# A change to a kernel

A Trainium2 kernel in raw Bass. Each change is traced through the code before it is run; then its result is given, and at the end why.

## The inputs

From the reference program:

~~~python
D_MODEL = 1024
BATCH = 1
SEQ = 512
DEPTH = 1
GRID_W = 64
CTX_LEN = 256
RET_HEADS = 4
RET_DK = 128
RET_DV = 128
RET_CHUNK = 128
WIN_HEADS = 8
WIN_KV_HEADS = 2
WIN_HEAD_DIM = 64
WINDOW = 128
WIN_BLOCK = 128
NA_HEADS = 8
NA_HEAD_DIM = 64
NA_ROWS_MAX = 8
NA_COLS = 16
N_EXPERTS = 16
EXPERT_HIDDEN = 1024
CAPACITY_FACTOR = 2
N_BRANCHES = 3
N_MOD = 6
ROPE_BASE = 10000.0
EPS = 1e-6
NEG_INF = -1e30
RET_QK = RET_HEADS * RET_DK
RET_V = RET_HEADS * RET_DV
WIN_Q = WIN_HEADS * WIN_HEAD_DIM
WIN_KV = WIN_KV_HEADS * WIN_HEAD_DIM
NA_W = NA_HEADS * NA_HEAD_DIM
IN_SPLITS = (('q_r', RET_QK), ('k_r', RET_QK), ('v_r', RET_V), ('g_r', RET_V),
             ('q_w', WIN_Q), ('k_w', WIN_KV), ('v_w', WIN_KV),
             ('q_n', NA_W), ('k_n', NA_W), ('v_n', NA_W),
             ('gates', N_BRANCHES * D_MODEL))
IN_COLS = 2 * RET_QK + 2 * RET_V + WIN_Q + 2 * WIN_KV + 3 * NA_W + N_BRANCHES * D_MODEL
KV_NAMES = ('k_r', 'v_r', 'k_w', 'v_w', 'k_n', 'v_n')
def setup_inputs(seed=0):
    out = dict(first_inputs(seed))
    for name, value in second_inputs(seed + 1).items():
        if name != "x":
            out[name + "_2"] = value
    return out
def setup_inputs(seed=0):
    import zlib
    import numpy as np
    out = dict(_drawn_inputs(seed))
    spreads = {}
    factors = {'b_mod': 2.985,
     'g_mix': 7.649,
     'g_ffn': 7.759,
     'ret_gn': 8.0,
     'win_sink': 8.0,
     'na_rpb': 8.0,
     'mla_q_norm_2': 8.0,
     'mla_kv_norm_2': 6.026,
     'gla_af_b_2': 5.416,
     'gla_ab_b_2': 5.725,
     'pool_scale_2': 4.481,
     'gla_af_w2_2': 3.973,
     'gla_ab_w2_2': 3.941,
     'gla_norm_2': 4.794}
    for name, (base, spread) in spreads.items():
        noise = np.random.default_rng([zlib.crc32(name.encode()), seed]).standard_normal(out[name].shape)
        drawn = base * np.exp(spread * noise) if base else spread * noise
        out[name] = jnp.asarray(drawn.astype(out[name].dtype))
    for name, factor in factors.items():
        out[name] = (out[name] * factor).astype(out[name].dtype)
    return out
~~~

## The kernel

This version passes the check below. Parts that the changes do not touch are left out, as marked.

~~~python
import concourse.bass as bass
from concourse import mybir
from contextlib import ExitStack
import numpy as np
P = 128
D = 1024
KT = D // P
CTX, SEQ = 256, 512
TOK = CTX + SEQ
TT = TOK // P
EPS = 1e-6
# ... lines 12 to 18 stand in the diff
B1 = dict(q_r=0, k_r=512, v_r=1024, g_r=1536, q_w=2048, k_w=2560, v_w=2688, q_n=2816, k_n=3328,
          v_n=3840, gates=4352)
# ... lines 21 to 28 left out
def stream_plan():
    def cols(w, lead, name, c0, n):
        return [((name, t), w, lead, None, np.arange(c0 + t * P, c0 + t * P + P)) for t in range(n)]
    def rhs(w, lead, name, c0, n, per=2):
# ... lines 33 to 45 left out
        for b, w, rows in ((0, "w_ret", None), (1, "w_win", win_rows), (2, "w_na", None)):
# ... lines 47 to 52 left out
        for kind in ("exp_gate", "exp_up", "exp_down"):
            for e in (0, 1):
                out += rhs("w_" + kind, (0, 2 * j + e), (kind, j, e), 0, FF, per=1)
    for l in LAYERS:
# ... lines 57 to 61 left out
        small = np.full(P, -1)
# ... lines 63 to 78 left out
        for f in range(0, KT, 2):
            for b, wb in ((0, "w_branch_mla_2"), (1, "w_branch_pool_2"), (2, "w_branch_gla_2")):
                for g in (f, f + 1):
                    c0 = B2["merge"] + b * D + g * P
                    out.append((("gate", l, b, g), w, (l,), None, np.arange(c0, c0 + P)))
# ... lines 84 to 89 stand in the diff
PARAMS = (("bmod", 96), ("gmix", 16), ("gffn", 8), ("gfinal", 8), ("cond", 16), ("cond2", 16),
# ... lines 91 to 98 left out
NPAR = _at
# ... lines 100 to 102 left out
for _n, _c in CONST:
    CCOL[_n] = (_at, _at + _c)
# ... lines 105 to 111 stand in the diff
    put = lambda n, a: c.__setitem__((slice(None), slice(*CCOL[n])), a)
# ... lines 113 to 135 left out
    row, col = (t // 64).astype(f), (t % 64).astype(f)
# ... lines 137 to 157 left out
    return {
# ... lines 159 to 161 left out
        "t_mla": np.concatenate([cm, sm], 1).astype(f),
# ... lines 163 to 170 stand in the diff
    plan = [p[0] for p in stream_plan()]
    rounds = padded_tiles(len(plan)) // (NSLOT * 2)
# ... lines 173 to 181 stand in the diff
        small = sbuf("small", 520)
        psum = ctx.enter_context(nc.psum_tensor("psum", [P, 8 * 512], f32))
        sems = {}
        def sem(name):
            if name not in sems:
                sems[name] = ctx.enter_context(nc.semaphore(name))
            return sems[name]
        psum_free = [sem(f"psum_free{i}") for i in range(3)]
        loaded = [sem(f"weights_loaded{i}") for i in range(NSLOT)]
        psum_full = sem("psum_full")
        group_no = {}
        def cols(*name):
            g = group_no[name]
            return psum[:, (g % 3) * 1024:(g % 3) * 1024 + 1024]
# ... lines 196 to 204 left out
        def split(ap, **kw):
            (k, v), = kw.items()
            return ap.rearrange(f"p ({k} n) -> p {k} n", **kw)
# ... lines 208 to 211 left out
        def tok_view(ap, chunks):
            if chunks is ALL:
                return split(ap, a=2)
            return ap[:, CTX:TOK]
        def wide(col, like):
            return col.to_broadcast([P, like])
        modA = split(small[:, 0:96], a=48)
        gmA = split(small[:, 96:112], a=KT)
# ... lines 220 to 223 left out
        gmB = split(small[:, 200:216], a=KT)
# ... lines 225 to 248 left out
            def next(self, name, n=1):
                self.seen[name] = self.seen.get(name, 0) + n
                return sem(name), self.at(self.seen[name], name)
# ... lines 252 to 254 left out
            def sig(self, name, n=1):
                self.made[name] = self.made.get(name, 0) + n
                self.last = (sem(name), self.made[name], name)
                return sem(name), n
# ... lines 259 to 262 left out
            def own(self):
                s, v, key = self.last
                return s, self.at(v, key)
            def written(self, *name):
                return psum_full, self.at(group_no[name] + 1, "groups")
            def taken(self, *name):
                g = group_no[name]
                return psum_free[g % 3], self.at(g // 3 + 1, "slot")
            def begin(self, it, per):
                self.it, self.per, self.start = it, per, (dict(self.seen), dict(self.made))
# ... lines 273 to 283 left out
        RET = 6144
        rQ, rK = split(area(RET, 2048), a=4), split(area(RET + 2048, 3072), a=4)
        rV = split(area(RET + 5120, 3072), a=TT)
        rSG = split(area(RET + 8192, 2048), a=4)
# ... lines 288 to 296 left out
        WIN = 6144
        wQ = split(area(WIN, 2048), a=4)
        wK, wV = area(WIN + 2048, TOK), split(area(WIN + 2816, TOK), a=TT)
# ... lines 300 to 302 left out
        NA = 6144
        nQ, nK = split(area(NA, 2048), a=4), split(area(NA + 2048, 3072), a=4)
        nV = split(area(NA + 5120, 3072), a=TT)
# ... lines 306 to 315 left out
        nRs = area(ARENA - TOK, TOK)
# ... lines 317 to 333 left out
        YG, YM, YP = (split(area(i * 3072, 3072), a=4) for i in range(3))
        G = 3072
        gQ, gK = split(area(G, 1536), a=2), split(area(G + 1536, 1536), a=2)
        gV = split(area(G + 3072, 3072), a=TT)
        gSM = area(G + 6144, TOK)
# ... lines 339 to 350 left out
        SILU = split(area(G + 20224, 2 * TOK), a=2)
        M = 6144
        mQ, mK = split(area(M, 6144), a=8), split(area(M + 6144, 6144), a=8)
# ... lines 354 to 360 left out
        mSil = split(area(23040, 2 * TOK), a=2)
# ... lines 362 to 371 left out
        def spans(name, qi):
            if name == "win":
                lo, hi = max(qi - 1, 0), min(qi + 1, 3)
# ... lines 375 to 378 left out
# ... lines 379 to 385 stand in the diff
                state["g"] += 1
                if g >= 3:
                    pe.wait_ge(psum_free[g % 3], E.at(g // 3, "slot"))
                return psum[:, (g % 3) * 1024:(g % 3) * 1024 + 1024]
            def mm(o, lhsT, rhs, start, stop):
                return nc.tensor.matmul(o, lhsT, rhs, start=start, stop=stop)
            def flip(o, a):
                return nc.tensor.transpose(o, a, C("ident")[0:a.shape[0], 0:a.shape[0]])
            def refill(ins):
                if state["owed"]:
                    ins.then_inc(sem("weights_used"), state["owed"])
                    state["owed"] = 0
            def weights(*name):
                n = state["tile"]
                assert plan[n] == name, (plan[n], name)
                state["tile"] += 1
                if n % 2 == 0:
                    u = n // 2
                    pe.wait_ge(loaded[u % NSLOT], E.at(16 * (u // NSLOT + 1), "ring"))
                at = (n // 2 % NSLOT) * UNIT + (n % 2) * 1024
                return ring[:, at:at + 1024]
            def done(n=1):
                for _ in range(n):
                    state["ended"] += 1
                    if state["ended"] % 2 == 0:
                        state["owed"] += 1
            def project(name, w, src, nk, chunks, M=P, src0=0):
                ps = group(*name)
                for k in range(nk):
                    for ci, (c0, n) in enumerate(chunks):
                        ins = mm(ps[0:M, ci * 512:ci * 512 + n], w[:, k, 0:M],
                                 src[:, k, c0 - src0:c0 - src0 + n], k == 0, k == nk - 1)
# ... lines 418 to 438 stand in the diff
# ... lines 439 to 516 left out
                            project_tile(("gate", *tags, b, g), ("gate", key, b, g), chunks)
# ... lines 518 to 522 left out
            def w_out(key, tiles, chunks):
                pe.wait_ge(*E.next("merged_ready", KT))
                for f in range(KT):
                    w = split(weights(*tiles(f)), a=KT)
                    project(("out", key, f), w, mMG, KT, chunks)
                    done()
# ... lines 529 to 537 stand in the diff
                pe.wait_ge(*E.taken("q_r", t))
            rotations(("q_r",), C("rot_r"), lambda t: rQ[:, t, :], range(4))
# ... lines 540 to 551 stand in the diff
# ... lines 552 to 569 left out
            for kind in ("mean", "var"):
                for h in range(4):
                    if kind == "mean":
                        pe.wait_ge(*E.taken("rY", h))
                        src = A3[:, h, :]
                    else:
                        pe.wait_ge(*E.next("squares_ready"))
                        src = rSq[:, h, :]
                    ps = group("r" + kind, h)
                    ins = mm(ps[:, 0:SEQ], C("ones"), src, True, True)
                    ins.then_inc(psum_full, 1)
# ... lines 581 to 593 stand in the diff
            rotations(("q_w",), C("rot_w"), lambda t: wQ[:, t, :], range(4))
            pe.wait_ge(*E.taken("k_w"))
# ... lines 596 to 598 left out
            def win_score(ps, t, hh, qi):
                L, tiles = spans("win", qi)
# ... lines 601 to 611 left out
            for t in range(4):
# ... lines 613 to 624 stand in the diff
                k = nK[hh * 64:hh * 64 + 64, t, :]
# ... lines 626 to 634 left out
# ... lines 635 to 641 stand in the diff
                    ins = flip(ps[:, k * P:(k + 1) * P], H3[:, k, CTX + tt * P:CTX + (tt + 1) * P])
                ins.then_inc(psum_full, 1)
# ... lines 644 to 716 left out
            while state["g"] % 3:
                ps = group("pad", state["g"])
                ins = mm(ps[:, 0:2], C("ident"), C("ident")[:, 0:2], True, True)
                ins.then_inc(psum_full, 1)
            assert state["owed"] == 1 and state["tile"] % 2 == 0, state
# ... lines 722 to 728 stand in the diff
            state["g"] += 6 * (turns - 1)
            state["tile"] += 48 * (turns - 1)
            state["ended"] = state["tile"]
# ... lines 732 to 742 left out
            for l in LAYERS:
                own = ALL if l == 0 else IMG
                if l == 0:
# ... lines 746 to 757 stand in the diff
# ... lines 758 to 766 left out
                for d in range(2):
                    for cp in range(3):
                        ps = group("KT", l, d, cp)
                        for i in range(2):
                            for t in range(2):
                                c = 2 * cp + i
# ... lines 773 to 780 stand in the diff
                for d, order in enumerate(SCAN):
                    for c in order[:-1]:
                        ps = group("U", l, d, c)
                        for h in range(4):
                            hp = 64 * (h % 2)
                            at = d * 1536 + c * 256 + (h // 2) * P + hp
# ... lines 787 to 791 left out
                for c in OWN_CHUNKS[l]:
                    QI, QS, KS, AT = gChunk(c % 2)
# ... lines 794 to 820 left out
                    project_tile((("ggate", l), t), ("ggate", l, t), own)
                for t in range(2):
                    project_tile((("mq", l), t), ("mq", l, t), own)
                project_tile((("mkv", l), 0), ("mkv", l), ALL)
# ... lines 825 to 873 left out
                    project_tile((("mgate", l), t), ("mgate", l, t), own)
                for g in range(4):
                    project_tile((("px", l, g), 0), ("px", l, g), own)
                    project_tile((("pgate", l, g), 0), ("pgate", l, g), own)
                w = split(weights("pool_w", l)[:, 0:512], a=4)
                for g in range(4):
# ... lines 880 to 883 left out
                    ins.then_inc(psum_full, 1)
                done()
                pe.wait_ge(*E.next("branches_ready", 4))
# ... lines 887 to 893 stand in the diff
# ... lines 894 to 905 left out
# ... lines 906 to 921 stand in the diff
                pP, pT, _ = pw
                us = units(ATT[name])
                base = unit_base[name]
                def exps(i):
                    t, hh, qi = us[i]
                    L, _ = spans(name, qi)
                    col = (t % 2) * 8 + qi * 2 + hh
# ... lines 929 to 952 left out
            def gates(key, chunks):
                base = E.seen.get("merged_ready", 0)
                for f in range(0, KT, 2):
                    if f:
# ... lines 957 to 962 stand in the diff
            act.wait_ge(*E.next("params_loaded", 16))
            act_(cond.rearrange("p a b -> p (a b)"), Pm("cond"), ACT.Silu).then_inc(*E.sig("cond_ready"))
            act_(cond2.rearrange("p a b -> p (a b)"), Pm("cond2"), ACT.Silu).then_inc(*E.sig("cond2_ready"))
            act_(lt1, Pm("decay"), ACT.Abs).then_inc(*E.sig("act_step"))
            act.wait_ge(*E.own())
            act_(lt2, lt1, ACT.Exp, scale=-1.0).then_inc(*E.sig("act_step"))
            act.wait_ge(*E.own())
# ... lines 970 to 985 stand in the diff
# ... lines 986 to 996 left out
            act_(tick[:, 0:1], C("eps"), ACT.Copy).then_inc(*E.sig("act_stage_done"))
# ... lines 998 to 1017 stand in the diff
            act.wait_ge(*E.next("dve_stage_done"))
            act.wait_ge(*E.next("pool_stage_done"))
            gates(0, IMG)
# ... lines 1021 to 1027 stand in the diff
            act.wait_ge(*E.next("pool_stage_done"))
# ... lines 1029 to 1050 left out
            for l in LAYERS:
                own = ALL if l == 0 else IMG
                view = (lambda a: a) if l == 0 else img
                if l == 0:
                    act.wait_ge(*E.next("ctx2_loaded", 16))
                    act.wait_ge(*E.next("residual_ready", KT))
# ... lines 1057 to 1071 stand in the diff
                        ps = cols("decay", l, d, t)
                        bias = Pm(("afb", "abb")[d] + str(l))[:, t:t + 1]
# ... lines 1074 to 1090 left out
                def chunk_exps(c):
                    QI, QS, KS, _ = gChunk(c % 2)
# ... lines 1093 to 1113 left out
                base = 8 * l
# ... lines 1115 to 1121 stand in the diff
                act.wait_ge(*E.next("pool_stage_done"))
                act_(mKR[64:96, :], gSM[64:96, :], ACT.Copy).then_inc(*E.sig("rope_key_ready"))
                act.wait_ge(*E.next("rope_key_ready"))
                for t in range(2):
                    act.wait_ge(*E.written("mq", l, t))
                    ps = cols("mq", l, t)
                    if t:
                        act.wait_ge(*E.next("squares_used"))
# ... lines 1130 to 1144 stand in the diff
                if l == 0:
                    attention(("mlac", 0), attn_area(MW), before=("mla", 0))
                act.wait_ge(*E.own())
                act_(tick[:, 0:1], C("eps"), ACT.Copy).then_inc(*E.sig("act_stage_done"))
                act.wait_ge(*E.next("dve_stage_done"))
                act.wait_ge(*E.next("pool_stage_done"))
                base = 8 * l + 4
# ... lines 1152 to 1163 stand in the diff
                    if l == 0:
                        act_(pX[:, x0 + 8:x0 + 8 + CTX], ps[:, 0:CTX], ACT.Copy)
                        act_(pX[:, x0 + 280:x0 + 408], ps[:, CTX:384], ACT.Copy)
# ... lines 1167 to 1173 stand in the diff
                    evac(("out", ("l", l), f), tok_view(mOUT[:, f, :], own), own)
# ... lines 1175 to 1178 left out
        def _(dve):
            E = Eng(dve, "dve")
            V = nc.vector
            stt, tt_, ts_ = V.scalar_tensor_tensor, V.tensor_tensor, V.tensor_scalar
            def inverse_std(name, rs, width, chunks, n, mark="var_ready"):
# ... lines 1184 to 1192 left out
                V.reciprocal(r, r).then_inc(*E.sig("dve_step"))
# ... lines 1194 to 1203 stand in the diff
                dve.wait_ge(*E.own())
                p0, p1 = (64, 96) if name[0] == "kr" else (0, x.shape[0])
                tt_(tmp, ps[p0:p1, 0:SEQ], sin, ALU.mult).then_inc(*E.read("rot", *name))
                tt_(x, x, cos, ALU.mult).then_inc(*E.sig("dve_step"))
# ... lines 1208 to 1215 left out
            def attention(name, pw, y, col0, sink=False):
# ... lines 1217 to 1219 left out
                def maxes(i):
                    t, hh, qi = us[i]
                    L, _ = spans(name, qi)
# ... lines 1223 to 1317 left out
                       Pm("gffn").rearrange("p (a b) -> p a b", b=1), ALU.add, ALU.mult).then_inc(*E.sig("dve_step"))
# ... lines 1319 to 1325 stand in the diff
            for t in range(4):
# ... lines 1327 to 1391 left out
            V.memset(tick[:, 1:2], 0.0).then_inc(*E.sig("dve_stage_done"))
# ... lines 1393 to 1398 stand in the diff
                stt(R3[:, f, CTX:TOK], ps[:, 0:SEQ], modA[:, 16 + f, 0:1], R3[:, f, CTX:TOK],
                           ALU.mult, ALU.add).then_inc(*E.read("out", 0, f))
                dve.wait_ge(*E.taken("out", 0, f))
                V.tensor_copy(tick[:, 4:5], R3[:, f, TOK - 1:TOK]).then_inc(*E.sig("residual_ready"))
# ... lines 1403 to 1495 left out
                        V.tensor_copy(tick[:, 4:5], R3[:, f, TOK - 1:TOK]).then_inc(*E.sig("residual_ready"))
# ... lines 1497 to 1500 left out
            for l in LAYERS:
                own = ALL if l == 0 else IMG
                view = (lambda a: a) if l == 0 else (lambda a: a[:, CTX:TOK])
                L = str(l)
# ... lines 1505 to 1508 left out
                if l == 0:
                    dve.wait_ge(*E.next("ctx2_loaded", 16))
# ... lines 1511 to 1517 stand in the diff
                        dve.wait_ge(*E.written("decay", l, d, t))
                        ps = cols("decay", l, d, t)
                        bias = Pm(("afb", "abb")[d] + L)[:, t:t + 1]
# ... lines 1521 to 1564 left out
                def chunk_exponents(c):
                    QI, QS, KS, _ = gChunk(c % 2)
# ... lines 1567 to 1581 left out
                def chunk_products(c):
                    QI, QS, KS, _ = gChunk(c % 2)
# ... lines 1584 to 1681 left out
        def _(pool):
            E = Eng(pool, "pool")
            G_ = nc.gpsimd
            pool.dma_start(par[:, :], dram["params"]).then_inc(sem("params_loaded"), 16)
# ... lines 1686 to 1691 stand in the diff
            pool.dma_start(area(WIN + 3584, 1024), dram["t_win"]).then_inc(sem("win_tables_loaded"), 16)
            pool.dma_start(nMask, dram["t_colmask"]).then_inc(sem("mask_loaded"), 16)
            for h in range(8):
                for half in range(2):
# ... lines 1696 to 1702 stand in the diff
# ... lines 1703 to 1706 left out
# ... lines 1707 to 1727 stand in the diff
                pool.wait_ge(*E.next("dve_stage_done"))
                pool.dma_start(pCnt, dram["t_count"]).then_inc(sem("counts_loaded"), 16)
# ... lines 1730 to 1732 left out
                if l == 1:
                    for b in range(2):
                        ins = G_.memset(pX[:, b * (TOK + 32) + 8:b * (TOK + 32) + 264], 0.0)
# ... lines 1736 to 1742 stand in the diff
                    lo = 0
# ... lines 1744 to 1758 left out
                    for x0, c0, n in segs:
# ... lines 1760 to 1765 stand in the diff
# ... lines 1766 to 1768 left out
        def _(sp):
# ... lines 1770 to 1786 left out
    plan = stream_plan()
    out = np.zeros((padded_tiles(len(plan)), P, 1024), np.float32)
    for i, (name, w, lead, rows, cols) in enumerate(plan):
# ... lines 1790 to 1807 left out
    col = lambda v: v.reshape(-1, P).T
# ... lines 1809 to 1827 left out
def kernel(**inputs):
# ... lines 1829 to 1843 left out
# ... lines 1844 to 1849 stand in the diff
~~~

## The check

Each version is built for the chip and then run in the instruction-level simulator with its race detector on. The run must end, and the outputs must be finite and agree with the reference within bounds. A version can fail by a data race, a semaphore race, a deadlock, NaN or inf, wrong values, a read of memory that it has not written, or a refusal by the build. The simulator fills memory that was never written with NaN and refuses most reads of bytes that still belong to an earlier tile. The race detector takes semaphore waits and drains, with what follows from them, as order. Queue order serves between TensorE's matmuls and transposes, except in the row-tile case below; on another engine it does not order a compute instruction's write after an earlier compute instruction's read, whatever the distance. It also counts as data races, when nothing orders them, two engines on one PSUM bank and 32-partition quadrant, reads included; two matmuls from different row tiles of one tiling mode into one bank and quadrant; and two Pool instructions in which different Q7 cores both read or both write the same 16 partitions, the cores being counted from each operand's start partition. A wait on an engine's compute instruction covers its earlier compute instructions. Most reads of SBUF or PSUM bytes last written under another tensor's name are refused, padding included.

## Change 1, to the kernel above

~~~diff
--- before.py
+++ after.py
@@ -12,7 +12,9 @@
 NE, CAP, FF = 16, 64, 1024
 PAIRS = NE // 2
 UNIT = 2048
-NSLOT = 6
+NSLOT = 4
+SPLIT = {"q_r", "k_r", "v_r", "g_r", "q_w", "k_w", "v_w", "q_n", "k_n", "v_n", "gate", "gq", "gk", "gv",
+         "small", "ggate", "mq", "mkv", "mgate", "px", "pgate"}
 ALL = ((0, 384), (384, 384))
 IMG = ((CTX, SEQ),)
 CLAMP = 1280.0
@@ -84,6 +86,8 @@
                 out.append((("branch", l, b, f), wb, (l,), None, np.arange(f * P, f * P + 2 * P)))
         out += cols("w_out_2", (l,), ("w_out", l), 0, KT)
     return out
+def is_split(name):
+    return (name[0] if isinstance(name[0], str) else name[0][0]) in SPLIT
 def padded_tiles(n):
     per = NSLOT * (UNIT // 1024)
     return -(-n // per) * per
@@ -105,7 +109,7 @@
     _at += _c
 NCONST = _at
 DW = 1408
-ARENA = 53184 - 2 * KT * TOK - NSLOT * UNIT - NPAR - NCONST - 520
+ARENA = 53184 - 2 * KT * TOK - NSLOT * UNIT - 4096 - NPAR - NCONST - 520
 def constants():
     f = np.float32
     c = np.zeros((P, NCONST), f)
@@ -163,8 +167,8 @@
         "t_colmask": colmask.astype(f),
         "t_count": np.broadcast_to(inv_count.reshape(1, -1), (P, 4 * TOK)).astype(f),
     }
-def program(nc, dram, out):
-    f32 = mybir.dt.float32
+def program(nc, dram, scratch, out):
+    f32, f32r = mybir.dt.float32, mybir.dt.float32r
     ACT = mybir.ActivationFunctionType
     ALU = mybir.AluOpType
     AXX = mybir.AxisListType.X
@@ -173,9 +177,15 @@
     with ExitStack() as ctx:
         def sbuf(name, cols):
             return ctx.enter_context(nc.sbuf_tensor(name, [P, cols], f32))
-        R3 = sbuf("residual", KT * TOK)[:, :].rearrange("p (k t) -> p k t", k=KT)
-        H3 = sbuf("hidden", KT * TOK)[:, :].rearrange("p (k t) -> p k t", k=KT)
+        with nc.sbuf_tensor("residual", [P, KT * TOK], f32) as R, nc.sbuf_tensor("hidden", [P, KT * TOK], f32) as H:
+            R3, H3 = (a[:, :].rearrange("p (k t) -> p k t", k=KT) for a in (R, H))
+        Hhi, Hlo = (ctx.enter_context(nc.sbuf_tensor(n, [P, KT * TOK], f32r))[:, :].rearrange("p (k t) -> p k t", k=KT)
+                    for n in ("hidden_high", "hidden_low"))
         ring = sbuf("ring", NSLOT * UNIT)
+        parts = ctx.enter_context(nc.sbuf_tensor("weight_parts", [P, 4096], f32r))[:, :]
+        parts = parts.rearrange("p (s x n) -> p s x n", s=2, x=2)
+        split_tiles = [n for n, name in enumerate(plan) if is_split(name)]
+        split_reader = []
         par = sbuf("params_sb", NPAR)
         con = sbuf("consts_sb", NCONST)
         arena = sbuf("arena", ARENA)
@@ -379,7 +389,7 @@
         @block.tensor
         def _(pe):
             E = Eng(pe, "pe")
-            state = dict(g=0, tile=0, owed=0, ended=0)
+            state = dict(g=0, tile=0, owed=0, ended=0, token=0)
             def group(*name):
                 g = state["g"]
                 group_no[name] = g
@@ -418,21 +428,51 @@
                         if k == 0 and ci == 0:
                             refill(ins)
                 ins.then_inc(psum_full, 1)
-            def project_tile(tile, name, chunks):
-                w = split(weights(*tile), a=KT)
-                project(name, w, H3, KT, chunks)
+            def part_products(hi, lo):
+                return ((hi, Hhi), (hi, Hlo), (lo, Hhi))
+            def weight_parts(*name):
+                weights(*name)
+                i = len(split_reader)
+                assert split_tiles[i] == state["tile"] - 1
+                pe.wait_ge(sem("tile_split"), i + 1)
+                return parts[:, i % 2, 0, :], parts[:, i % 2, 1, :]
+            def project_tile(tile, name, chunks, first=False):
+                hi, lo = weight_parts(*tile)
+                ps = group(*name)
+                for k in range(KT):
+                    if first:
+                        pe.wait_ge(*E.next("hidden_ready"))
+                    for n, (w, h) in enumerate(part_products(split(hi, a=KT), split(lo, a=KT))):
+                        for ci, (c0, cn) in enumerate(chunks):
+                            ins = mm(ps[:, ci * 512:ci * 512 + cn], w[:, k, :], h[:, k, c0:c0 + cn],
+                                     k == 0 and n == 0, k == KT - 1 and n == 2)
+                            if k == 0 and n == 0 and ci == 0:
+                                refill(ins)
+                ins.then_inc(psum_full, 1)
+                split_reader.append((psum_full, state["g"]))
                 done()
-            def project_tokens(tiles, name, src, n=512):
-                ws = [split(weights(*t), a=2) for t in tiles]
-                for t in range(TT):
-                    ps = group(*name, t)
-                    for k in range(KT):
-                        ins = mm(ps[:, 0:n], src[:, k, t * P:(t + 1) * P], ws[k // 2][:, k % 2, :],
-                                 k == 0, k == KT - 1)
-                        if k == 0:
-                            refill(ins)
-                    ins.then_inc(psum_full, 1)
-                done(len(tiles))
+            def project_tokens(tiles, name):
+                ps = [group(*name, p) for p in range(TT // 2)]
+                for i, tile in enumerate(tiles):
+                    hi, lo = weight_parts(*tile)
+                    for j in range(2):
+                        k = 2 * i + j
+                        for t in range(TT):
+                            for n, (w, h) in enumerate(part_products(split(hi, a=2), split(lo, a=2))):
+                                ins = mm(ps[t // 2][:, (t % 2) * 512:(t % 2 + 1) * 512],
+                                         h[:, k, t * P:(t + 1) * P], w[:, j, :],
+                                         k == 0 and n == 0, k == KT - 1 and n == 2)
+                                if j == 0 and t == 0 and n == 0:
+                                    refill(ins)
+                            if k == KT - 1 and t % 2:
+                                ins.then_inc(psum_full, 1)
+                    if i < len(tiles) - 1:
+                        ins.then_inc(sem("token_tile_used"), 1)
+                        state["token"] += 1
+                        split_reader.append((sem("token_tile_used"), state["token"]))
+                    else:
+                        split_reader.append((psum_full, state["g"]))
+                    done()
             def modulation(name, blocks, c):
                 for b in range(blocks):
                     ps = group(name, "row", b)
@@ -529,9 +569,8 @@
             pe.wait_ge(*E.next("cond_ready"))
             modulation("mod1", 6, cond)
             statistics("mix", KT, ALL, nSq)
-            pe.wait_ge(*E.next("hidden_ready", KT))
             for t in range(4):
-                project_tile(("q_r", t), ("q_r", t), IMG)
+                project_tile(("q_r", t), ("q_r", t), IMG, first=t == 0)
             for t in range(4):
                 project_tile(("k_r", t), ("k_r", t), ALL)
             for t in range(4):
@@ -540,12 +579,12 @@
             for t in range(4):
                 pe.wait_ge(*E.taken("k_r", t))
             rotations(("k_r",), C("rot_r"), lambda t: rK[:, t, CTX:TOK], range(4))
-            project_tokens([("v_r", i) for i in range(4)], ("v_r",), H3)
+            project_tokens([("v_r", i) for i in range(4)], ("v_r",))
             for t in range(4):
                 project_tile(("g_r", t), ("g_r", t), IMG)
             pe.wait_ge(*E.next("rotated", 8))
-            for t in range(TT):
-                pe.wait_ge(*E.taken("v_r", t))
+            for p in range(TT // 2):
+                pe.wait_ge(*E.taken("v_r", p))
             def ret_scores(h):
                 for pr in range(3):
                     ps = group("rS", h, pr)
@@ -581,13 +620,15 @@
             for t in range(4):
                 project_tile(("q_w", t), ("q_w", t), IMG)
             project_tile(("k_w", 0), ("k_w",), ALL)
-            w = split(weights("v_w", 0), a=KT)
+            hi, lo = weight_parts("v_w", 0)
             ps = group("v_w")
             for t in range(TT):
                 for k in range(KT):
-                    ins = mm(ps[:, t * P:(t + 1) * P], H3[:, k, t * P:(t + 1) * P], w[:, k, :], k == 0,
-                             k == KT - 1)
+                    for n, (w, h) in enumerate(part_products(split(hi, a=KT), split(lo, a=KT))):
+                        ins = mm(ps[:, t * P:(t + 1) * P], h[:, k, t * P:(t + 1) * P], w[:, k, :],
+                                 k == 0 and n == 0, k == KT - 1 and n == 2)
             ins.then_inc(psum_full, 1)
+            split_reader.append((psum_full, state["g"]))
             done()
             for t in range(4):
                 pe.wait_ge(*E.taken("q_w", t))
@@ -613,12 +654,12 @@
                 project_tile(("q_n", t), ("q_n", t), IMG)
             for t in range(4):
                 project_tile(("k_n", t), ("k_n", t), ALL)
-            project_tokens([("v_n", i) for i in range(4)], ("v_n",), H3)
+            project_tokens([("v_n", i) for i in range(4)], ("v_n",))
             for t in range(4):
                 pe.wait_ge(*E.taken("q_n", t))
                 pe.wait_ge(*E.taken("k_n", t))
-            for t in range(TT):
-                pe.wait_ge(*E.taken("v_n", t))
+            for p in range(TT // 2):
+                pe.wait_ge(*E.taken("v_n", p))
             pe.wait_ge(*E.next("bias_ready", 8))
             def na_score(ps, t, hh, qi):
                 q = nQ[hh * 64:hh * 64 + 64, t, qi * P:(qi + 1) * P]
@@ -635,7 +676,7 @@
             merge(0, IMG, [split(Y, a=4) for Y in (YA, YB, YC)], (), src0=CTX)
             w_out(0, lambda f: ("w_out", f), IMG)
             statistics("ffn", KT, IMG, nSq)
-            pe.wait_ge(*E.next("hidden_ready", KT))
+            pe.wait_ge(*E.next("ffn_hidden_ready", KT))
             for tt in range(4):
                 ps = group("HT", tt)
                 for k in range(KT):
@@ -722,7 +763,7 @@
             assert state["ended"] == state["tile"]
             turns = PAIRS - 1
             with pe.Fori(0, turns) as it:
-                E.begin(it, {"groups": 6, "slot": 2, "ring": 16 * 4, "expert_hidden": 1})
+                E.begin(it, {"groups": 6, "slot": 2, "ring": 16 * 24 // NSLOT, "expert_hidden": 1})
                 pair("loop", 0, it + 1)
                 assert state["owed"] == 1
                 E.end(turns)
@@ -746,12 +787,11 @@
                     pe.wait_ge(*E.next("cond2_ready"))
                 modulation(("mod2", l), 3, cond2)
                 statistics(("pre", l), KT, ALL, nSq)
-                pe.wait_ge(*E.next("hidden_ready", KT))
                 for t in range(2):
-                    project_tile((("gq", l), t), ("gq", l, t), own)
+                    project_tile((("gq", l), t), ("gq", l, t), own, first=t == 0)
                 for t in range(2):
                     project_tile((("gk", l), t), ("gk", l, t), ALL)
-                project_tokens([(("gv", l), i) for i in range(4)], ("gv", l), H3)
+                project_tokens([(("gv", l), i) for i in range(4)], ("gv", l))
                 project_tile(("small", l), ("small", l), ALL)
                 w2 = weights("decay_w2", l)
                 pe.wait_ge(*E.taken("small", l))
@@ -773,8 +813,8 @@
                                 ins = flip(ps[:, (2 * i + t) * P:(2 * i + t + 1) * P],
                                            gT1[:, 2 * d + t, c * P:(c + 1) * P])
                         ins.then_inc(psum_full, 1)
-                for t in range(TT):
-                    pe.wait_ge(*E.taken("gv", l, t))
+                for p in range(TT // 2):
+                    pe.wait_ge(*E.taken("gv", l, p))
                 for d in range(2):
                     for cp in range(3):
                         pe.wait_ge(*E.taken("KT", l, d, cp))
@@ -887,7 +927,7 @@
                 merge(("l", l), own, [YM, YP, YG], (l,))
                 w_out(("l", l), lambda f: (("w_out", l), f), own)
                 statistics(("post", l), KT, own, nSq)
-            assert state["tile"] == len(plan)
+            assert state["tile"] == len(plan) and len(split_reader) == len(split_tiles)
             totals["groups"] = state["g"]
         @block.scalar
         def _(act):
@@ -906,16 +946,36 @@
             def root(rs, need="var_ready"):
                 act.wait_ge(*E.next(need))
                 act_(rs, rs, ACT.Sqrt).then_inc(*E.sig("std_ready"))
-            def shift_in(mod, col, chunks):
+            def high():
+                i = E.made.get("high_written", 0)
+                n = split_tiles[i]
+                act.wait_ge(loaded[n // 2 % NSLOT], 16 * (n // 2 // NSLOT + 1))
+                if i >= 2:
+                    act.wait_ge(*split_reader[i - 2])
+                at = (n // 2 % NSLOT) * UNIT + (n % 2) * 1024
+                act_(parts[:, i % 2, 0, :], ring[:, at:at + 1024], ACT.Copy).then_inc(*E.sig("high_written"))
+            def token_evac(name, dst):
+                for i in range(4):
+                    high()
+                for p in range(TT // 2):
+                    evac((*name, p), dst[:, 2 * p:2 * p + 2, :].rearrange("p a n -> p (a n)"), n=1024)
+            def shift_in(mod, col, chunks, parted=True):
                 for k in range(KT):
                     act.wait_ge(*E.next("scaled_ready"))
                     if chunks is ALL:
                         act_(H3[:, k, 0:CTX], H3[:, k, 0:CTX], ACT.Identity, bias=mod[:, col + k, 1:2])
-                    act_(H3[:, k, CTX:TOK], H3[:, k, CTX:TOK], ACT.Identity, bias=mod[:, col + k, 0:1])\
-                        .then_inc(*E.sig("hidden_ready"))
-            def evac(name, dst, chunks=None, n=None, func=ACT.Copy, parts=(0, P), **kw):
+                    ins = act_(H3[:, k, CTX:TOK], H3[:, k, CTX:TOK], ACT.Identity, bias=mod[:, col + k, 0:1])
+                    if not parted:
+                        ins.then_inc(*E.sig("ffn_hidden_ready"))
+                        continue
+                    ins.then_inc(*E.sig("act_step"))
+                    act.wait_ge(*E.own())
+                    act_(Hhi[:, k, :], H3[:, k, :], ACT.Copy).then_inc(*E.sig("hidden_high"))
+            def evac(name, dst, chunks=None, n=None, func=ACT.Copy, rows=(0, P), ahead=False, **kw):
+                if ahead:
+                    high()
                 act.wait_ge(*E.written(*name))
-                ps = cols(*name)[parts[0]:parts[1], :]
+                ps = cols(*name)[rows[0]:rows[1], :]
                 src = ps[:, 0:n] if chunks is None else bank_view(ps, chunks)
                 act_(dst, src, func, **kw).then_inc(*E.read(*name))
             def attention(name, pw, sink=False, before=None):
@@ -957,6 +1017,8 @@
                         act.wait_ge(*E.upto("merged_ready", base + f))
                     for b in range(3):
                         for g in (f, f + 1):
+                            if (f, b) != (KT - 2, 2):
+                                high()
                             evac(("gate", key, b, g), tok_view(mSG[:, 2 * b + g % 2, :], chunks),
                                  chunks, func=ACT.Sigmoid)
                 act.wait_ge(*E.upto("merged_ready", base + KT))
@@ -970,16 +1032,17 @@
             act_(lt1, lt2, ACT.Ln, bias=1.0).then_inc(*E.sig("decay_ln"))
             act.wait_ge(*E.next("residual_loaded", 16))
             squares(R3, KT, nSq)
+            high()
+            high()
             root(nRs)
             shift_in(modA, 0, ALL)
             for t in range(4):
-                evac(("q_r", t), rQ[:, t, :], IMG)
+                evac(("q_r", t), rQ[:, t, :], IMG, ahead=True)
             for t in range(4):
-                evac(("k_r", t), tok_view(rK[:, t, :], ALL), ALL)
-            for t in range(TT):
-                evac(("v_r", t), rV[:, t, :], n=512)
+                evac(("k_r", t), tok_view(rK[:, t, :], ALL), ALL, ahead=True)
+            token_evac(("v_r",), rV)
             for t in range(4):
-                evac(("g_r", t), rSG[:, t, :], IMG, func=ACT.Silu)
+                evac(("g_r", t), rSG[:, t, :], IMG, func=ACT.Silu, ahead=True)
             for h in range(4):
                 act.wait_ge(*E.next("exponent_ready"))
                 e = rE if h % 2 == 0 else YC[:, 0:DW]
@@ -998,20 +1061,19 @@
             act.wait_ge(*E.next("dve_stage_done"))
             act.wait_ge(*E.next("pool_stage_done"))
             for t in range(4):
-                evac(("q_w", t), wQ[:, t, :], IMG, scale=0.125)
-            evac(("k_w",), tok_view(wK, ALL), ALL)
-            evac(("v_w",), wV.rearrange("p a n -> p (a n)"), n=TOK)
+                evac(("q_w", t), wQ[:, t, :], IMG, scale=0.125, ahead=True)
+            evac(("k_w",), tok_view(wK, ALL), ALL, ahead=True)
+            evac(("v_w",), wV.rearrange("p a n -> p (a n)"), n=TOK, ahead=True)
             attention("win", attn_area(AT1), sink=True)
             act.wait_ge(*E.own())
             act_(tick[:, 0:1], C("eps"), ACT.Copy).then_inc(*E.sig("act_stage_done"))
             act.wait_ge(*E.next("dve_stage_done"))
             act.wait_ge(*E.next("pool_stage_done"))
             for t in range(4):
-                evac(("q_n", t), nQ[:, t, :], IMG, scale=0.125)
+                evac(("q_n", t), nQ[:, t, :], IMG, scale=0.125, ahead=True)
             for t in range(4):
-                evac(("k_n", t), tok_view(nK[:, t, :], ALL), ALL)
-            for t in range(TT):
-                evac(("v_n", t), nV[:, t, :], n=512)
+                evac(("k_n", t), tok_view(nK[:, t, :], ALL), ALL, ahead=True)
+            token_evac(("v_n",), nV)
             attention("na", attn_area(AT2))
             act.wait_ge(*E.own())
             act_(tick[:, 0:1], C("eps"), ACT.Copy).then_inc(*E.sig("act_stage_done"))
@@ -1021,7 +1083,7 @@
             img = lambda a: a[:, CTX:TOK]
             squares(R3, KT, nSq, img, before=lambda k: act.wait_ge(*E.next("residual_ready")))
             root(img(nRs))
-            shift_in(modA, 24, IMG)
+            shift_in(modA, 24, IMG, parted=False)
             act.wait_ge(*E.own())
             act_(tick[:, 0:1], C("eps"), ACT.Copy).then_inc(*E.sig("act_stage_done"))
             act.wait_ge(*E.next("dve_stage_done"))
@@ -1057,15 +1119,17 @@
                     squares(R3, KT, nSq)
                 else:
                     squares(R3, KT, nSq, before=lambda k: act.wait_ge(*E.next("residual_updated")))
+                high()
+                high()
                 root(nRs)
+                act.wait_ge(*E.next("residual_saved", 16))
                 shift_in(modB, 0, ALL)
                 for t in range(2):
-                    evac(("gq", l, t), tok_view(gQ[:, t, :], own), own, scale=0.125)
+                    evac(("gq", l, t), tok_view(gQ[:, t, :], own), own, scale=0.125, ahead=True)
                 for t in range(2):
-                    evac(("gk", l, t), tok_view(gK[:, t, :], ALL), ALL)
-                for t in range(TT):
-                    evac(("gv", l, t), gV[:, t, :], n=512)
-                evac(("small", l), tok_view(gSM, ALL), ALL)
+                    evac(("gk", l, t), tok_view(gK[:, t, :], ALL), ALL, ahead=True)
+                token_evac(("gv", l), gV)
+                evac(("small", l), tok_view(gSM, ALL), ALL, ahead=True)
                 for d in range(2):
                     for t in range(2):
                         act.wait_ge(*E.written("decay", l, d, t))
@@ -1115,7 +1179,7 @@
                 for t in range(4):
                     if t >= 2:
                         act.wait_ge(*E.upto("silu_used", base + t - 1))
-                    evac(("ggate", l, t), tok_view(SILU[:, t % 2, :], own), own, func=ACT.Silu)
+                    evac(("ggate", l, t), tok_view(SILU[:, t % 2, :], own), own, func=ACT.Silu, ahead=True)
                 act.wait_ge(*E.own())
                 act_(tick[:, 0:1], C("eps"), ACT.Copy).then_inc(*E.sig("act_stage_done"))
                 act.wait_ge(*E.next("dve_stage_done"))
@@ -1130,15 +1194,18 @@
                     act_(tok_view(mSq[:, 0, :], own), bank_view(ps, own), ACT.Square)\
                         .then_inc(*E.sig("squares_ready"))
                     evac(("mq", l, t), tok_view(mRaw[:, t, :], own), own)
+                high()
                 root(view(mRs))
                 act.wait_ge(*E.written("mkv", l))
                 ps = cols("mkv", l)
                 act_(tok_view(mSq[:, 0, :], ALL), bank_view(ps, ALL), ACT.Square)\
                     .then_inc(*E.sig("squares_ready"))
                 evac(("mkv", l), tok_view(mKV, ALL), ALL)
+                high()
                 root(mRs)
+                high()
                 for h in range(8):
-                    evac(("uq", l, h), tok_view(mQ[0:96, h, :], own), own, parts=(0, 96), scale=96 ** -0.5)
+                    evac(("uq", l, h), tok_view(mQ[0:96, h, :], own), own, rows=(0, 96), scale=96 ** -0.5)
                 for t in range(TT):
                     evac(("uv", l, t), mV[:, t, :], n=512)
                 attention(("mla", l), attn_area(MW))
@@ -1152,12 +1219,13 @@
                 for t in range(4):
                     if t >= 2:
                         act.wait_ge(*E.upto("silu_used", base + t - 1))
-                    evac(("mgate", l, t), tok_view(mSil[:, t % 2, :], own), own, func=ACT.Silu)
+                    evac(("mgate", l, t), tok_view(mSil[:, t % 2, :], own), own, func=ACT.Silu, ahead=True)
                 act.wait_ge(*E.next("pads_zero"))
                 base = E.seen.get("pooled", 0)
                 for g in range(4):
                     if g >= 2:
                         act.wait_ge(*E.upto("pooled", base + g - 1))
+                    high()
                     act.wait_ge(*E.written("px", l, g))
                     ps = cols("px", l, g)
                     x0 = (g % 2) * (TOK + 32)
@@ -1167,7 +1235,7 @@
                         act_(pX[:, x0 + 408:x0 + 792], ps[:, 512:896], ACT.Copy).then_inc(*E.read("px", l, g))
                     else:
                         act_(pX[:, x0 + 280:x0 + 792], ps[:, 0:SEQ], ACT.Copy).then_inc(*E.read("px", l, g))
-                    evac(("pgate", l, g), tok_view(YP[:, g, :], own), own, func=ACT.Silu)
+                    evac(("pgate", l, g), tok_view(YP[:, g, :], own), own, func=ACT.Silu, ahead=True)
                 act.wait_ge(*E.upto("pooled", base + 4))
                 gates(("l", l), own)
                 for f in range(KT):
@@ -1194,10 +1262,20 @@
                 dve.wait_ge(*E.own())
             def scale_in(gain, chunks):
                 for k in range(KT):
-                    if chunks is ALL:
-                        stt(H3[:, k, 0:CTX], R3[:, k, 0:CTX], gain(k, 1), nRs[:, 0:CTX], ALU.mult, ALU.mult)
                     stt(H3[:, k, CTX:TOK], R3[:, k, CTX:TOK], gain(k, 0), nRs[:, CTX:TOK],
                         ALU.mult, ALU.mult).then_inc(*E.sig("scaled_ready"))
+            def scale_and_part(gain):
+                def low(k):
+                    dve.wait_ge(*E.next("hidden_high"))
+                    tt_(Hlo[:, k, :], H3[:, k, :], Hhi[:, k, :], ALU.subtract).then_inc(*E.sig("hidden_ready"))
+                for k in range(KT):
+                    stt(H3[:, k, 0:CTX], R3[:, k, 0:CTX], gain(k, 1), nRs[:, 0:CTX], ALU.mult, ALU.mult)
+                    stt(H3[:, k, CTX:TOK], R3[:, k, CTX:TOK], gain(k, 0), nRs[:, CTX:TOK],
+                        ALU.mult, ALU.mult).then_inc(*E.sig("scaled_ready"))
+                    if k >= 2:
+                        low(k - 2)
+                low(KT - 2)
+                low(KT - 1)
             def rope(name, x, cos, sin, tmp, mark=True):
                 dve.wait_ge(*E.written("rot", *name))
                 ps = cols("rot", *name)
@@ -1319,7 +1397,7 @@
             dve.wait_ge(*E.own())
             inverse_std("mix", nRs, TOK, ALL, D)
             dve.wait_ge(*E.next("residual_loaded", 16))
-            scale_in(lambda k, c: gmA[:, k, c:c + 1], ALL)
+            scale_and_part(lambda k, c: gmA[:, k, c:c + 1])
             dve.wait_ge(*E.next("ret_tables_loaded", 16))
             for t in range(4):
                 rope(("q_r", t), rQ[:, t, :], rCos, rSin, rTmp[:, 0:512])
@@ -1393,6 +1471,7 @@
             dve.wait_ge(*E.next("act_stage_done"))
             dve.wait_ge(*E.next("pool_stage_done"))
             merge(0, IMG)
+            dve.wait_ge(*E.next("residual_reloaded", 16))
             for f in range(KT):
                 dve.wait_ge(*E.written("out", 0, f))
                 ps = cols("out", 0, f)
@@ -1511,7 +1590,7 @@
                     dve.wait_ge(*E.next("residual_ready", 3 * KT))
                 else:
                     dve.wait_ge(*E.next("residual_updated", KT))
-                scale_in(lambda k, c: gmB[:, k, c:c + 1], ALL)
+                scale_and_part(lambda k, c: gmB[:, k, c:c + 1])
                 for d in range(2):
                     for t in range(2):
                         dve.wait_ge(*E.next("decay_abs"))
@@ -1686,6 +1765,15 @@
             pool.dma_start(con[:, :], dram["consts"]).then_inc(sem("consts_loaded"), 16)
             pool.dma_start(R3, dram["acts"]).then_inc(sem("residual_loaded"), 16)
             pool.dma_start(rTab, dram["t_ret"]).then_inc(sem("ret_tables_loaded"), 16)
+            def low(n=1):
+                for _ in range(n):
+                    i = E.made.get("tile_split", 0)
+                    t = split_tiles[i]
+                    pool.wait_ge(*E.next("high_written"))
+                    at = (t // 2 % NSLOT) * UNIT + (t % 2) * 1024
+                    G_.tensor_tensor(parts[:, i % 2, 1, :], ring[:, at:at + 1024], parts[:, i % 2, 0, :],
+                                     ALU.subtract).then_inc(*E.sig("tile_split"))
+            low(18)
             G_.memset(tick[:, 2:3], 0.0).then_inc(*E.sig("pool_stage_done"))
             pool.wait_ge(*E.next("act_stage_done"))
             pool.wait_ge(*E.next("dve_stage_done"))
@@ -1696,7 +1784,7 @@
                     src = bass.AP(dram["rpb"].tensor, (h * 15 + 1 - half) * 127, [[1, 64], [127, 14], [1, 64]])
                     pool.dma_start(nB[64 * half:64 * half + 64, h, :].rearrange("p (a c) -> p a c", a=14), src)\
                         .then_inc(sem("bias_loaded"), 16)
-            pool.dma_start(R3[:, :, 0:CTX], dram["ctx2"]).then_inc(sem("ctx2_loaded"), 16)
+            low(6)
             pool.wait_ge(*E.next("mask_loaded", 16))
             pool.wait_ge(*E.next("bias_loaded", 16 * 16))
             for h in range(8):
@@ -1707,21 +1795,34 @@
             G_.memset(tick[:, 2:3], 0.0).then_inc(*E.sig("pool_stage_done"))
             pool.wait_ge(*E.next("act_stage_done"))
             pool.wait_ge(*E.next("dve_stage_done"))
+            low(12)
             pool.wait_ge(*E.own())
             G_.memset(tick[:, 2:3], 0.0).then_inc(*E.sig("pool_stage_done"))
             pool.wait_ge(*E.next("act_stage_done"))
             pool.wait_ge(*E.next("dve_stage_done"))
+            low(22)
+            pool.wait_ge(*E.written("gate", 0, 2, KT - 1))
+            pool.dma_start(R3[:, :, CTX:TOK], dram["acts"][:, :, CTX:TOK]).then_inc(sem("residual_reloaded"), 16)
+            pool.dma_start(R3[:, :, 0:CTX], dram["ctx2"]).then_inc(sem("ctx2_loaded"), 16)
             pool.wait_ge(*E.own())
             G_.memset(tick[:, 2:3], 0.0).then_inc(*E.sig("pool_stage_done"))
             pool.wait_ge(*E.next("act_stage_done"))
             pool.wait_ge(*E.next("dve_stage_done"))
             pool.dma_start(eWR, dram["router"]).then_inc(sem("router_loaded"), 16)
             for l in LAYERS:
+                if l == 0:
+                    pool.wait_ge(*E.next("ctx2_loaded", 16))
+                    pool.wait_ge(*E.next("residual_ready", 3 * KT))
+                else:
+                    pool.wait_ge(*E.own())
+                pool.dma_start(scratch, R3).then_inc(sem("residual_saved"), 16)
+                low(15)
                 pool.wait_ge(*E.own())
                 G_.memset(tick[:, 2:3], 0.0).then_inc(*E.sig("pool_stage_done"))
                 pool.wait_ge(*E.next("act_stage_done"))
                 pool.wait_ge(*E.next("dve_stage_done"))
                 pool.dma_start(area(MW, 1024), dram["t_mla"]).then_inc(sem("mla_tables_loaded"), 16)
+                low(3)
                 pool.wait_ge(*E.own())
                 G_.memset(tick[:, 2:3], 0.0).then_inc(*E.sig("pool_stage_done"))
                 pool.wait_ge(*E.next("act_stage_done"))
@@ -1736,7 +1837,9 @@
                 ins.then_inc(*E.sig("pads_zero"))
                 pool.wait_ge(*E.next("pads_zero"))
                 pool.wait_ge(*E.next("counts_loaded", 16))
+                low(4)
                 for g in range(4):
+                    low()
                     pool.wait_ge(*E.taken("px", l, g))
                     u = pX[:, (g % 2) * (TOK + 32):(g % 2 + 1) * (TOK + 32)]
                     a, w = u, TOK + 32
@@ -1760,6 +1863,12 @@
                         ins = G_.tensor_tensor(pO[:, g, c0:c0 + n], pO[:, g, c0:c0 + n], u[:, x0:x0 + n],
                                                ALU.subtract)
                     ins.then_inc(*E.sig("pooled"))
+                    low()
+                low(22)
+                pool.wait_ge(*E.written("gate", ("l", l), 2, KT - 1))
+                pool.wait_ge(*E.next("residual_saved", 16))
+                pool.dma_start(R3, scratch).then_inc(sem("residual_reloaded"), 16)
+                pool.wait_ge(sem("residual_reloaded"), 16 * (l + 2))
                 for k in range(KT):
                     pool.wait_ge(*E.next("update_ready"))
                     v = slice(0, TOK) if l == 0 else slice(CTX, TOK)
@@ -1844,6 +1953,7 @@
     f32 = mybir.dt.float32
     dram = {k[3:]: nc.dram_tensor(k, v.shape, f32, kind="ExternalInput").ap() for k, v in arrays.items()}
     out = nc.dram_tensor("out_x", (P, KT, SEQ), f32, kind="ExternalOutput").ap()
-    program(nc, dram, out)
+    scratch = nc.dram_tensor("saved_residual", (P, KT, TOK), f32, kind="Internal").ap()
+    program(nc, dram, scratch, out)
     got = run_bass_kernel_spmd(nc, [arrays], core_ids=[0]).results[0]["out_x"]
     return got.transpose(1, 0, 2).reshape(D, SEQ).T.reshape(1, SEQ, D)
~~~

### Trace

1. The hunks, in order.
- NSLOT goes 6→4, and `SPLIT`/`is_split` name the tiles to be split. ARENA subtracts 4096 more. `program` takes `scratch`, and f32r appears.
- `residual`/`hidden` are entered and left; `hidden_high`/`hidden_low` (f32r) are then allocated. `parts` holds 2 slots × hi/lo × 1024.
- PE: `weight_parts`, three-product `project_tile`, `project_tokens` with three groups open, `v_w`, and `ffn_hidden_ready`. Loop ring step is 16*24//NSLOT.
- ACT: `high()`, `token_evac`, a split `shift_in`, `evac(rows, ahead)`, and a `residual_saved` wait.
- DVE: `scale_and_part` and a `residual_reloaded` wait.
- Pool: `low(n)`, moved ctx2 load, scratch save and reload. Host: the `saved_residual` DRAM tensor.

2. Space. The ring was 6*2048 = 12288 columns; it is now 4*2048 + 4096 = 12288. ARENA is unchanged, provided the two f32r tensors reuse the 2*6144 columns freed by the `with`. The intended aliasing is Hhi on R3 and Hlo on H3. Released in nested order and requested at equal sizes, they should land there.

3. Is each aliased byte read under the name that last wrote it? For k, DVE reads R3[k] in both `stt` instructions and writes H3[k], then signals `scaled_ready`. ACT shifts H3[k], waits `E.own()`, and copies to Hhi[k], over R3[k]. DVE waits `hidden_high` and writes Hlo[k] = H3[k] - Hhi[k] in place, with identical patterns. All 768 columns are covered, context included. PE reads only Hhi/Hlo in these stages. FFN reads H3 from CTX on, freshly written by `scale_in` and `shift_in(parted=False)`. The names agree.

4. Does ACT's Hhi write race its own earlier square reads of R3? Those squares are signalled to PE, and PE's statistics feed DVE. `root` waits `var_ready`, then `scaled_ready` is waited. That chain orders the write after the reads.

5. R3 restoration. In phase 0, Pool waits `E.written("gate", 0, 2, KT - 1)`, which covers the last Hhi read, then reloads the image columns and ctx2. DVE waits `residual_reloaded` 16 before its residual `stt`. In layer 0, Pool waits ctx2 16 and `residual_ready` 24, then saves. ACT waits `residual_saved` 16 before Hhi. The reload waits for the last gate and for the save, and Pool then waits for 32. Layer 1 saves after `E.own()`, with `residual_updated` the likely last signal; ACT's wait is 32 and the final reload wait is 48. The reload waits are 16*(l+2) exactly. Overwriting scratch in layer 1 follows the completed reload of layer 0. The Trainium skill's DMA page says only the full count of a completion semaphore shows landing, and these are full counts.

6. Counts of high/low. Phase 0, ACT stage 1: 2 + 4 + 4 + 4 + 4 = 18, against `low(18)`. Win: 4+1+1 = 6. Na: 4+4+4 = 12. Gates: 24 minus 2 = 22. Total 58; tiles are 16 + 6 + 12 + 24 = 58. Per layer: 2+2+2+4+1+4 = 15; then 3; then 4; then 8; then 22, making 52. Tiles are gq2, gk2, gv4, small1, ggate4, mq2, mkv1, mgate4, px4, pgate4, gate24 = 52. These match.

7. Slot reuse in `parts`. `high` for i=2 waits `split_reader[0]`, the psum_full value of q_r 0. PE waited `tile_split` 1, so Pool's read of hi 0 is done too. Pool's lo write for i waits `high_written` i+1 and inherits that order. Middle case i=10: it waits `split_reader[8]`, `token_tile_used` 1, on the last matmul of v_r 0. i=13 waits psum_full of the last v_r group. Both hold.

8. Ring reuse. PE no longer reads the ring for split tiles; ACT and Pool do. `weights_used` is raised by a PE matmul after the tile's work, which followed `tile_split`, hence both reads. ACT waits `loaded` itself, and its wait must pass before the next refill of that slot. No wait can be met by the wrong load.

9. Deadlock by looking ahead? At gv, ACT runs four highs before evacuating. The last is ggate 0: with gv 0 at tile n it is n+6, after small and decay_w2. With eight tiles in the ring it needs the unit near n-2 or n-3 released, and that unit is reported by gv 0's first matmul at the latest. For mkv, the highs for mgate 0 and 1 pass over the up-projection tiles. Their number is in lines left out, with slack up to about five; mQ and mV sizes suggest about three. px: g=0 prepares px 1 and pgate 1, Pool's two `low()` calls bracket the pooling, and ACT at g=2 needs `pooled` base+1, already given at g=0. No cycle appears.

10. `project_tokens` PSUM. Three groups are 3*1024 columns, six banks, one bank per t. `start` occurs once per bank (k=0, n=0). The PSUM page says a first matmul clears bits over its bank; no other open group shares that bank. Increments fall at t=1,3,5 of k=7, so group order is kept. `group()` waits for earlier frees: gk or k_n are evacuated by ACT before the token highs, and rotations are freed by DVE. `v_w` shares banks across t but finishes each t before the next starts.

11. Could the first tile's early start let evacuation overwrite nRs or other arena bytes in use? Its psum_full needs k=7, hence `hidden_ready` 8, so all scaling is finished.

12. Loop. 48 tiles are 24 units; 24 mod 4 = 0, so slots repeat, and each slot loads 6 times, 96 per turn. 16*24//4 = 96. No split tile lies in the loop. SP's lines are left out, but `rounds` follows NSLOT.

13. Legality. ACT, DVE and Pool write f32r in SBUF; Pool touches no PSUM; both matmul operands are f32r. Low parts keep the rounding remainder, and three products leave an error near the product of the two low parts. The Trainium skill does not say how finely f32r rounds.

14. Stage signals. Pool's stage signals come later than before, but the highs they depend on precede ACT's own stage signals in every stage. `ffn_hidden_ready` gets 8 increments and 8 are waited.

15. Weighing. No certain fault is found. The riskiest access is Hhi written over R3, closed by `act.wait_ge(*E.next("residual_saved", 16))` and `scaled_ready`; the residue is allocator reuse, f32r handling and the unseen stream spacing. The forecast is a pass.

Verdict before the run: it passes the check (chance of passing: 77 in 100).

### Result

The version deadlocked.

~~~text
DeadlockException: Deadlock detected!
simulate(): machine quiescent with 11 timeline(s) still parked — deadlock:
  Core 0: PL waits for ACT, ACT waits for PE, PE waits for PL.
  The program has branches, so an instruction said to be still to come may never run.
  Core 0: PL is stuck at I-16799 (TensorTensor, kernel.py:1774): high_written (Sem139) is 73 and must be >= 74. ACT I-12804 (Activation, kernel.py:956) would add 1, but comes 3 instructions after I-12799, where ACT is stuck; 88 more instructions would add to it.
  Core 0: ACT is stuck at I-12799 (Activation, kernel.py:1194): squares_used (Sem111) is 28 and must be >= 29. PE I-5690 (Matmult, kernel.py:401) would add 1, but comes 51 instructions after I-5638, where PE is stuck; 22 more instructions would add to it.
  Core 0: PE is stuck at I-5638 (EventSemaphore, just before kernel.py:401): tile_split (Sem112) is 73 and must be >= 74. PL I-16799 (TensorTensor, kernel.py:1774) would add 1, but PL is stuck at it; 88 more instr
~~~

## Trying a fix

The message, cut at its end, closes a ring: Pool waits for `high_written` 74 (at 73), ACT for `squares_used` 29 (at 28), PE for `tile_split` 74 (at 73). Phase 0 prepares 58 tiles and layer 0's first stage 15, ending at mq 1, so the 74th is mkv. ACT waits for `squares_used` at `t == 1` of the mq loop, but the new `high()` for mkv stands after that loop. PE projects mkv directly after mq 1, likely before the sum over mq's squares that raises `squares_used`. A repair can prepare mkv before that wait. Slot 73 % 2 was read last by mq 0, index 71, so after `written("mq", l, 1)` it is free. The printed px, pgate and gate loops already prepare ahead; both layers share the mended line.

~~~diff
--- before.py
+++ after.py
@@ -1191,9 +1191,9 @@
                     ps = cols("mq", l, t)
                     if t:
+                        high()
                         act.wait_ge(*E.next("squares_used"))
                     act_(tok_view(mSq[:, 0, :], own), bank_view(ps, own), ACT.Square)\
                         .then_inc(*E.sig("squares_ready"))
                     evac(("mq", l, t), tok_view(mRaw[:, t, :], own), own)
-                high()
                 root(view(mRs))
                 act.wait_ge(*E.written("mkv", l))
~~~

The mkv high part now needs only its load and mq 0's completed group, both available before `squares_used`. Pool can subtract, PE can project mkv and reach the sums. The stage still holds three `high()` calls against `low(3)`, and no memory is added. The remaining risks are later: the look-ahead to mgate across up-projection tiles that are left out, the restored residual in two layers, and races that the deadlock hid. Chance of passing: 77 in 100.

The patched version passed the check.

The run confirms that the cycle is gone and that no later deadlock, race or wrong value was hidden behind it; the patched version was not run on a chip. The patch cures the fault and keeps the split. "needs only its load and mq 0's completed group" is false: the call follows `act.wait_ge(*E.written("mq", l, t))` at `t` = 1, so it also needs mq 1's group. Neither version prepares mkv's high part during mq 1's products, since in both the call stands behind that wait. The "likely" order of the sums is fixed by the printed PE lines.

## Why change 1 failed

The rule comes from the code and the message: each engine runs its own stream in order, so a call that stands behind a wait cannot help to meet it. Before the change PE took this tile straight from the ring: `weights` waited at most for its load, and `group` for a PSUM slot, which ACT frees by evacuating `ggate` 3, ahead of its `squares_used` wait. A chip would hang too, since the Trainium skill's page on debugging hangs lists an unsatisfiable set of semaphore waits as a usual cause.

The trace in hindsight. Step 9 went wrong with "No cycle appears". It tested lookahead at `gv`, at the `mgate` highs and at `px`, but never the high for `mkv` itself.

Step 6 had counted "then 3" for that stage and matched totals, 52 against 52. The totals were right but say nothing about where each call stands among ACT's other waits. Step 14 compared highs only with stage signals.

The printed code was enough. PE issues `mq` 0, `mq` 1 and `mkv` with nothing between. The squares of `mq` 0 need `E.written("mq", l, 0)`, so PE's matmul over them can come only after `mkv`, although that matmul itself is left out. Numbering the highs from 58 would have shown 73 made and `mkv` as the next. The patched version makes the same number of calls, with this one ahead of the wait.

To carry over. When one engine prepares tiles for another through an in-order helper, number each preparation call and place it against the preparer's own waits. Any wait that only the consumer can meet after tile n must come after the call for tile n; matching totals do not show this.
